# A change to a kernel

A Trainium2 kernel in raw Bass. Each change is traced through the code before it is run; then its result is given, and at the end why.

## The inputs

From the reference program:

~~~python
D_MODEL = 1024
BATCH = 1
SEQ = 256
DEPTH = 2
N_MEM = 256
XA_HEADS = 4
XA_HD = D_MODEL // XA_HEADS
W_A = D_MODEL
H_A = 8
HD_A = W_A // H_A
CONV_A = 4
C_RG = 8.0
W_B = D_MODEL // 2
POOL_WINDOWS = (2, 4, 8, 16)
G_B = len(POOL_WINDOWS)
HD_B = W_B // G_B
IN_AB = 2 * W_A + W_B
OUT_AB = W_A + W_B
CONV_C = 31
D_FF = 3 * D_MODEL
CONV_F = 3
EPS = 1e-6
N_EVEN = (DEPTH + 1) // 2
N_ODD = DEPTH // 2
DEPTH_2 = 1
HEAD_DIM = 64
BLOCK = 128
DIL_PATTERNS = ((128, 1), (512, 4), (2048, 16))
N_DIL_GROUPS = 3
DIL_HEADS_PER_GROUP = 8
DIL_HEADS = N_DIL_GROUPS * DIL_HEADS_PER_GROUP
DIL_WIDTH = DIL_HEADS * HEAD_DIM
DIL_MERGED = DIL_HEADS_PER_GROUP * HEAD_DIM
SWA_WINDOW = 128
SWA_Q_HEADS = 16
SWA_KV_HEADS = 2
SWA_Q_WIDTH = SWA_Q_HEADS * HEAD_DIM
SWA_KV_WIDTH = SWA_KV_HEADS * HEAD_DIM
IN_WIDTHS = (DIL_WIDTH, DIL_WIDTH, DIL_WIDTH, SWA_Q_WIDTH, SWA_KV_WIDTH, SWA_KV_WIDTH, D_MODEL, D_MODEL)
IN_WIDTH = sum(IN_WIDTHS)
MOE_GROUPS = 4
EXPERTS_PER_GROUP = 8
def setup_inputs(seed=0):
    out = dict(first_inputs(seed))
    for name, value in second_inputs(seed + 1).items():
        if name != "x":
            out[name + "_2"] = value
    return out
def setup_inputs(seed=0):
    import zlib
    import numpy as np
    out = dict(_drawn_inputs(seed))
    spreads = {}
    factors = {'a_gate_x_b': 8.0,
     'a_gate_a_b': 8.0,
     'c_norm': 8.501,
     'c_b_pw1': 14.597,
     'c_ln_b': 7.907,
     'c_b_pw2': 2.7,
     'xa_norm': 8.0,
     'xa_mem_norm': 6.512,
     'f_dw_b': 8.106,
     'b_group_2': 8.0,
     'b_router_2': 2.939,
     'c_dw_b': 8.0,
     'c_ln_g': 3.129}
    for name, (base, spread) in spreads.items():
        noise = np.random.default_rng([zlib.crc32(name.encode()), seed]).standard_normal(out[name].shape)
        drawn = base * np.exp(spread * noise) if base else spread * noise
        out[name] = __import__('jax').numpy.asarray(drawn.astype(out[name].dtype))
    for name, factor in factors.items():
        out[name] = (out[name] * factor).astype(out[name].dtype)
    return out
~~~

## The kernel

This version passes the check below. Parts that the changes do not touch are left out, as marked.

~~~python
from contextlib import ExitStack, contextmanager
import numpy as np
import concourse.bass as bass
from concourse import mybir
F32 = mybir.dt.float32
F32R = mybir.dt.float32r
ACT = mybir.ActivationFunctionType
ALU = mybir.AluOpType
AX = mybir.AxisListType
P = 128
T = 256
TT = T // P
D = 1024
KC = D // P
SLAB = 1024
# ... lines 16 to 19 left out
NE = 32
# ... lines 21 to 24 left out
CONV_A, CONV_C, CONV_F = 4, 31, 3
# ... lines 26 to 29 left out
POOLS = (2, 4, 8, 16)
RAW = 12
HALF = RAW // 2
RING = 32
SPLIT = 4
# ... lines 35 to 41 stand in the diff
for _name, _k in PHASES:
    S0[_name] = _n
    _n += _k
# ... lines 45 to 51 left out
C0, _n = {}, 0
for _name, _k in COLS:
    C0[_name] = _n
    _n += _k
NCOL = _n
USES, USE0 = [], {}
def _uses(name, who):
    USE0[name] = len(USES)
    USES.extend(who)
# ... lines 61 to 76 left out
    return 3 * min(m, 4) + max(m - 4, 0)
FILLS = [[("win", n) for n in range(46 + 3 * m, 49 + 3 * m)] for m in range(4)]
FILLS += [[("win", n) for n in range(58, 62)], [("brd", 0), ("brd", 1)], [("brd", 2), ("brd", 3)]]
# ... lines 80 to 87 stand in the diff
_uses("pw1", "v" * 16)
_uses("k1", "v" * 8)
_uses("v1", "v" * 4)
_uses("q1", "v" * 8)
# ... lines 92 to 102 left out
NORMS = {n: i for i, n in enumerate(
# ... lines 104 to 115 left out
def glu_slab(base, J, kind, j):
    if kind == "d":
        return base + (6 + 3 * j if j <= J - 3 else 3 * J - (J - j))
# ... lines 119 to 127 stand in the diff
def fills_of(s):
    if s < SHORT0:
        return s // RAW + 1
# ... lines 131 to 144 left out
class At:
    def __init__(self, base, step=0, i=None):
        self.base, self.step, self.i = base, step, i
    def __add__(self, k):
        return At(self.base + k, self.step, self.i)
    def of(self, f):
        a = f(self.base)
        if self.i is None:
            return a
        return self.i * (f(self.base + self.step) - a) + a
class Program:
    def __init__(self, eng, chain):
        self.eng, self.chain, self.count, self.last, self.before = eng, chain, {}, None, []
    def done(self, ins, sem=None):
        sem = self.chain if sem is None else sem
        if self.last is not None:
            self.before = self.before[-1:] + [(self.last, self.count[self.last.name])]
        ins.then_inc(sem, 1)
        base, k = self.count.get(sem.name, (None, 0))
        self.count[sem.name] = (base, k + 1)
        self.last = sem
    def fence(self, back=0):
        if self.last is not None:
            sem, (base, k) = self.before[-back] if back else (self.last, self.count[self.last.name])
            self.eng.wait_ge(sem, k if base is None else base + k)
# ... lines 170 to 172 left out
        before = {s.name: self.count.get(s.name, (None, 0))[1] for s in raised}
# ... lines 174 to 182 left out
        self.last = last
def program(nc, stream, cols_in, konst_in, masks_in, x_in, mem_in, router_in, out):
    ctx = ExitStack()
    with ctx:
        first_free = (nc.sbuf_base + 63) // 64 * 64
        def sb(name, where, at_kb, shape, dt=F32):
            return nc.alloc_sbuf_tensor_at(name, shape, dt, offset=first_free + OFF[where] + int(at_kb * KB))
        sems = {}
        def S(name):
            if name not in sems:
                sems[name] = ctx.enter_context(nc.semaphore(name))
            return sems[name]
# ... lines 195 to 198 left out
        ah = sb("ah", "ah", 0, [P, KC, T], F32R)
        al = sb("al", "al", 0, [P, KC, T], F32R)
        mh = sb("mh", "mh", 0, [P, KC, T], F32R)
# ... lines 202 to 208 stand in the diff
        inv = sb("inv_count", "konst", 0.5, [P, 4, T])
        masks = sb("masks", "konst", 0.5, [P, 4, 3 * P])
        q_t = sb("q_t", "arena", 0, [P, KC, T])
        sq = sb("sq", "arena", 0, [P, KC, T])
# ... lines 213 to 219 stand in the diff
        hpad = sb("hpad", "arena", 24, [P, KC, T + CONV_C - 1])
        tap = sb("tap_products", "arena", 42, [P, 4, T])
        cv = sb("cv", "arena", 34, [P, KC, T])
        gpad = sb("gpad", "arena", 24, [P, 2, T + 2])
# ... lines 224 to 261 left out
        gates = sb("gates", "konst", 2.75, [P, TT, NE])
# ... lines 263 to 270 left out
        diag = sb("diag", "tmp", 4.5, [P, TT, P])
        rstd_b = sb("rstd_b", "tmp", 5.5, [P, T])
        sm = sb("small", "tmp", 6.5, [P, 128])
        ms, rcol, mhalf = sm[:, 0:2], sm[:, 2:4], sm[:, 4:6]
        nmax, den, rec, esink = sm[:, 6:8], sm[:, 8:10], sm[:, 10:12], sm[:, 12:14]
        sp8, n4sp, p4sp, hbx, hba, hbc = (sm[:, 16 + 8 * n:24 + 8 * n] for n in range(6))
        nsink = sm[:, 64:80]
        nmax4, den4, rec4, esink4 = (sm[:, 112 + 4 * n:116 + 4 * n] for n in range(4))
        lam_a, lam_e, lam_z, lam_q = (sm[:, 80 + 8 * n:88 + 8 * n] for n in range(4))
        mem_rstd = sb("mem_rstd", "memr", 0, [P, T])
        pw = [ctx.enter_context(nc.psum_tensor(f"pw{n}", [P, 512], F32)) for n in range(4)]
        acc = [ctx.enter_context(nc.psum_tensor(f"acc{n}", [P, 512], F32)) for n in range(4)]
        def acc_of(n):
            return acc[n // 2][:, (n % 2) * T:(n % 2) * T + T]
        def col(name, n=0, step=0, i=None):
            if i is None:
                return cols[:, C0[name] + n:C0[name] + n + 1]
            return cols[:, bass.ds(i * step + (C0[name] + n), 1)]
# ... lines 289 to 292 left out
        empty_v, empty_a = S("bank_emptied_vector"), S("bank_emptied_scalar")
        acc_full, acc_out = S("sum_full"), S("sum_taken")
        sq_ready, stat_full, ms_ready = S("squares"), S("sums_full"), S("mean_square")
        rstd_ready, diag_ready, bc_full = S("rstd_column"), S("diagonal"), S("spread_full")
        rstd_b_ready = S("rstd_spread")
        pair_hi, pair_lo = S("a_hi"), S("a_lo")
# ... lines 299 to 309 left out
        def wait_slab(eng, s):
            eng.wait_ge(slab_done, s.of(lambda n: n + 1))
        def wait_emptied(eng, u):
            eng.wait_ge(empty_v if USES[u] == "v" else empty_a, emptied(u))
        def wait_acc(eng, phase, n):
# ... lines 315 to 317 left out
            else:
                wait_slab(eng, At(S0[phase] + dict(PHASES)[phase] - 1))
# ... lines 320 to 433 left out
        def _(act):
            A = Program(act, S("scalar_chain"))
            def split(s):
                if s.base >= S0["moe"] or is_conv(s.base):
                    return
                wait_raw(act, s)
                if S0["v1"] <= s.base < S0["v1"] + SPLIT:
                    wait_slab(act, s + -(SPLIT + CW))
                elif s.base >= SPLIT:
                    wait_slab(act, s + -SPLIT)
                A.done(act.activation(wh[:, s.base % SPLIT, :], raw[:, slot_of(s.base), :], ACT.Copy), w_hi)
            def squares(src, ready, gain=None, name=None):
                for c in range(KC):
                    ready(c)
                    A.done(act.activation(sq[:, c, :], src[:, c, :], ACT.Square), sq_ready)
                    if gain is not None:
# ... lines 450 to 464 stand in the diff
            A.fence()
            A.done(act.activation(lam_e, lam_a, ACT.Exp, scale=-1.0), S("decay_exp"))
            def mem_hi(l, c):
# ... lines 468 to 493 stand in the diff
                    A.fence()
                    A.done(act.activation(t[h % 2][:], pw[u % 4][:, 0:T], ACT.Tanh, bias=hbx[:, h:h + 1], scale=0.5))
                    A.done(act.activation(t[2 + h % 2][:], pw[u % 4][:, T:2 * T], ACT.Tanh, bias=hba[:, h:h + 1],
                                          scale=0.5), empty_a)
                    A.fence()
                    A.done(act.activation(a_t[:, h, :], t[2 + h % 2][:], ACT.Exp, bias=n4sp[:, h:h + 1],
# ... lines 500 to 515 stand in the diff
                    split(At(S0[phase] + n + AHEAD))
            def cross(l):
                name, n_u = f"x{l}", USE0[f"x{l}"]
                for h in range(XH + 1):
                    if h < XH:
                        for qt in range(TT):
                            r, b = 2 * h + qt, pw[(n_u + x_score(h) + qt) % 4]
                            act.wait_ge(S("cross_max"), 2 * XH * l + r + 1)
                            A.done(act.activation(prob[:, h % 2, qt, :], b[:, 0:T], ACT.Exp,
                                                  bias=nmax[:, qt:qt + 1], accum_out=den[:, qt:qt + 1]), empty_a)
# ... lines 526 to 564 left out
            squares(x, lambda c: wait_new_x(act, "about", c), "xa_norm0")
            act.dma_start(mem1[:], mem_in).then_inc(S("mem_again"), 16)
# ... lines 567 to 572 left out
            squares(x, lambda c: wait_new_x(act, "wo0", c), "f_norm0")
            glu("f0", FJ)
            squares(x, lambda c: wait_new_x(act, "f0", c), "c_norm")
            def glu_tanh(c):
                wait_emptied(act, USE0["pw1"] + 2 * c + 1)
# ... lines 578 to 625 left out
            squares(x, lambda c: wait_new_x(act, "pw2", c), "xa_norm1")
# ... lines 627 to 629 left out
            squares(x, lambda c: wait_new_x(act, "wo1", c), "f_norm1")
            glu("f1", FJ)
            squares(x, lambda c: wait_new_x(act, "f1", c))
            squares(x, lambda c: act.wait_ge(S("x_normed"), c + 1), "g_mix")
# ... lines 634 to 694 left out
            squares(x, lambda c: wait_new_x(act, "wout", c))
            act.wait_ge(rstd_ready, NORMS["moe"] + 1)
# ... lines 697 to 765 left out
            squares(x, lambda c: wait_new_x(act, "moe", c))
        @block.gpsimd
        def _(pool):
            G = Program(pool, S("pool_chain"))
            def split(s):
                if s.base >= S0["moe"] or is_conv(s.base) or s.base % 2 == 0:
                    return
                pool.wait_ge(w_hi, s.of(lambda n: split_no(n) + 1))
                G.done(pool.tensor_tensor(wl[:, s.base % SPLIT, :], raw[:, slot_of(s.base), :],
                                          wh[:, s.base % SPLIT, :].bitcast(F32), ALU.subtract), w_lo_p)
            def splits(s, n):
                for k in range(n):
                    split(At(s + k + AHEAD))
            def rstd(name):
                pool.wait_ge(ms_ready, NORMS[name] + 1)
# ... lines 781 to 789 stand in the diff
                    rstd("mem")
                if n in (7, 10, 13, 16):
                    g = (n - 7) // 3
                    wait_emptied(pool, USE0["abin"] + g)
                    src = z[:, 16 + g, :]
                    for j in range(g + 1):
                        d, dst = 1 << j, t[2 + j % 2][:]
                        G.fence()
                        G.done(pool.tensor_copy(dst[:, 0:d], src[:, 0:d]))
                        G.done(pool.tensor_tensor(dst[:, d:T], src[:, d:T], src[:, 0:T - d], ALU.add))
                        src = dst
                    G.fence()
# ... lines 802 to 815 stand in the diff
                split(At(S0["q0"] + n + AHEAD))
                if n == 3:
                    pool.wait_ge(S("mem_again"), 16)
                    pool.wait_ge(rstd_b_ready, NORMS["mem"] + 1)
# ... lines 820 to 874 left out
        def _(dve):
            V = Program(dve, S("vector_chain"))
            def split(s):
                if s.base >= S0["moe"] or is_conv(s.base) or s.base % 2 == 1:
                    return
                dve.wait_ge(w_hi, s.of(lambda n: split_no(n) + 1))
                V.done(dve.tensor_tensor(wl[:, s.base % SPLIT, :], raw[:, slot_of(s.base), :],
                                         wh[:, s.base % SPLIT, :].bitcast(F32), ALU.subtract), w_lo_v)
            def splits(s, n):
                for k in range(n):
                    split(At(s + k + AHEAD))
            def norm_mean(name, bank=0):
# ... lines 887 to 897 stand in the diff
                V.fence()
            def pair_lo_parts(pair, gain):
                for c in range(KC):
                    dve.wait_ge(pair_hi, KC * PAIRS[pair] + c + 1)
                    V.done(dve.scalar_tensor_tensor(al[:, c, :], x[:, c, :], col(gain, c),
                                                    ah[:, c, :].bitcast(F32), ALU.mult, ALU.subtract), pair_lo)
            def take_sums(phase, bias=None):
# ... lines 905 to 915 left out
            def col_out(name, n, dst, scale=None, by=None, slab=None):
# ... lines 917 to 921 left out
                elif scale is None:
                    ins = dve.tensor_tensor(dst, b, by, ALU.mult)
                else:
                    ins = dve.scalar_tensor_tensor(dst, b, scale, by, ALU.mult, ALU.mult)
                V.done(ins, empty_v)
# ... lines 927 to 1035 stand in the diff
                    u = USE0[name] + 2 * half + q
                    V.done(dve.tensor_copy(v_m[:, q, half * 512:half * 512 + 512], pw[u % 4][:, :]), empty_v)
            for n in range(8):
                split(At(S0["about"] + n + AHEAD))
                dve.wait_ge(S("root"), 1)
                V.fence()
                V.done(dve.tensor_tensor(xr[:, n, :], xr[:, n, :], z[:, 8 + n, :], ALU.mult))
                V.fence()
                V.done(dve.tensor_tensor_scan(z[:, 8 + n, :], a_t[:, n, :], xr[:, n, :], 0.0, ALU.mult, ALU.add))
                V.fence()
                dve.wait_ge(S("gate_gelu"), n + 1)
                V.done(dve.tensor_tensor(xr[:, n, :], z[:, 8 + n, :], z[:, n, :], ALU.mult), S("ya_ready"))
                dve.wait_ge(S("ya_hi"), n + 1)
                V.done(dve.tensor_tensor(yl[:, n, :], xr[:, n, :], yh[:, n, :].bitcast(F32), ALU.subtract),
                       S("ya_lo"))
            splits(S0["about"] + 8, 4)
            take_sums("about")
            def normed_pair(name, pair, gain):
                pair_lo_parts(pair, gain)
                norm_mean(name)
            def queries(l):
                for n in range(8):
                    split(At(S0[f"q{l}"] + n + AHEAD))
# ... lines 1059 to 1171 left out
                            V.done(dve.scalar_tensor_tensor(hpad[:, c, CONV_C - 1:], ta, col("c_b_pw1", c), tb,
                                                            ALU.add, ALU.mult), S("glu_out"))
# ... lines 1174 to 1369 left out
            dve.wait_ge(rstd_ready, NORMS["moe"] + 1)
# ... lines 1371 to 1476 left out
        def _(pe):
            def tile3(dst, s, n, hi, lo, start, stop, **kw):
                w = slice(n * P, n * P + P)
                pe.matmul(dst, wh[:, s.base % SPLIT, w], hi, start=start, stop=False, **kw)
                pe.matmul(dst, wl[:, s.base % SPLIT, w], hi, start=False, stop=False, **kw)
                return pe.matmul(dst, wh[:, s.base % SPLIT, w], lo, start=False, stop=stop, **kw)
            def norm_sums(name, src, ready, bank):
# ... lines 1484 to 1488 left out
                last.then_inc(stat_full, 1)
            def sq_sums(name, bank=0):
                norm_sums(name, sq, lambda c: pe.wait_ge(sq_ready, KC * NORMS[name] + c + 1), bank)
            def norm_spread(name, bank=0):
                pe.wait_ge(diag_ready, TT * spread_no(name))
                for q in range(TT):
                    last = pe.matmul(acc[bank][:, T + q * P:T + q * P + P], ones[:], diag[:, q, :], start=True, stop=True)
                last.then_inc(bc_full, 1)
            def drain(u):
                for who, sem in (("v", empty_v), ("a", empty_a)):
                    if u and emptied(u - 1, who):
                        pe.wait_ge(sem, emptied(u - 1, who))
            def col_slab(s, u, hi, lo, wait_n=None, first_ready=None):
                wait_split(pe, s)
                if wait_n is not None:
                    pe.wait_ge(empty_v, wait_n)
                for k in range(KC):
                    if first_ready is not None:
                        first_ready(k)
                    last = tile3(pw[u % 4][:, 0:T], s, k, hi[:, k, :], lo[:, k, :], k == 0, k == KC - 1)
                last.then_inc(slab_done, 1)
# ... lines 1510 to 1531 left out
            def row_phase(name, order, ready, norm):
                if ACCS[name]:
                    pe.wait_ge(acc_out, KC * ACCS[name])
                if norm is not None:
                    pe.wait_ge(rstd_b_ready, NORMS[norm] + 1)
# ... lines 1537 to 1539 left out
            def pair_ready(pair):
                return lambda k: pe.wait_ge(pair_lo, KC * PAIRS[pair] + k + 1)
# ... lines 1542 to 1552 left out
            def values(s0, u0, hi, lo, half, hook=None):
                for q in range(TT):
                    wait_emptied(pe, u0 + 2 * half + q - 4)
# ... lines 1556 to 1559 left out
            def conv(hook):
                drain(USE0["v1"])
                pe.wait_ge(acc_out, KC * ACCS["pw2"])
                pe.wait_ge(rstd_b_ready, NORMS["c"] + 1)
# ... lines 1564 to 1638 left out
            def glu(name, J, pair, hook=None):
                base, u0 = S0[name], USE0[name]
                v0 = emptied(u0 - 1, "v")
                drain(u0)
                def bank_free(j, jj, kind):
                    if j < 2:
                        return
                    pe.wait_ge(empty_v, (jj + -2).of(lambda n: v0 + 2 * n + (1 if kind == "g" else 2)))
# ... lines 1647 to 1649 left out
                def step(j, i=None):
# ... lines 1651 to 1658 left out
                    if j >= 2:
                        if j == 2:
                            pe.wait_ge(acc_out, KC * ACCS[name])
                            pe.wait_ge(rstd_b_ready, NORMS[name] + 1)
# ... lines 1663 to 1668 left out
                        step(j, i)
                for j in range(rest, J):
                    step(j)
# ... lines 1672 to 1712 stand in the diff
                return lambda k=1: norm_spread(name) if k == 1 else None
            def cross_layer(l):
                sq_sums(f"xa{l}")
                col_phase(f"q{l}", 8, ah, al, pair_ready(f"q{l}"), spread_hook(f"xa{l}"))
                cross(l)
                row_phase(f"wo{l}", range(8),
                          lambda k: wait_emptied(pe, USE0[f"x{l}"] + x_turn(k // 2) + 2), f"xa{l}")
# ... lines 1720 to 1724 left out
            col_phase("k1", 8, mh, ml, lambda k: pe.wait_ge(S("m_lo"), KC + k + 1))
# ... lines 1726 to 1741 left out
            for q in range(TT):
                wait_emptied(pe, u + q - 4)
                dst, slot, tk = pw[(u + q) % 4][:, 0:P], s.base % SPLIT, slice(q * P, q * P + P)
# ... lines 1745 to 1770 left out
            def scores(m, g):
# ... lines 1772 to 1778 left out
                for qt in range(TT):
                    for e in range(2):
                        qc, kc, half = heads_at(kind, heads_of(m)[e], g)
# ... lines 1782 to 1810 left out
            drain(USE0["win"] + 41)
            pe.wait_ge(acc_out, KC * ACCS["brd"])
            pe.wait_ge(rstd_b_ready, NORMS["mix"] + 1)
# ... lines 1814 to 2026 left out
def _col_slabs(w):
    k, n = w.shape
    return w.reshape(k // P, P, n // P, P).transpose(2, 1, 0, 3).reshape(n // P, P, SLAB)
def _row_slabs(w):
    return w.reshape(-1, P, SLAB)
def _value_slabs(w):
    return w.reshape(4, 2, P, -1, 512).transpose(3, 0, 2, 1, 4).reshape(-1, P, SLAB)
# ... lines 2034 to 2057 left out
def _layout(i):
    a = {k: np.asarray(v) for k, v in i.items()}
    w_in = a["ab_w_in"][0]
    gates = np.zeros((4, P, SLAB), np.float32)
    for n in range(4):
        for e in range(2):
# ... lines 2064 to 2071 stand in the diff
    at = np.cumsum([0, 1536, 1536, 1536, 1024, 128, 128, 1024, 1024])
    qd, kd, vd, qs, ks, vs, gd, gs = (w2[:, at[n]:at[n + 1]] for n in range(8))
    qs = qs.reshape(D, 2, 8, 64).transpose(0, 2, 1, 3).reshape(D, D)
    win = [_col_slabs(qd), _col_slabs(kd), _col_slabs(qs), _value_slabs(vd), _col_slabs(ks), _col_slabs(vs),
           _col_slabs(gd), _col_slabs(gs)]
    br_swa = a["w_br_swa_2"][0].reshape(2, 8, 64, D).transpose(1, 0, 2, 3).reshape(D, D)
    about = _row_slabs(a["ab_w_out"][0])[[8, 9, 10, 11, 0, 1, 2, 3, 4, 5, 6, 7]]
    def ffn(l):
        up = _col_slabs(a["f_w_up"][l])
# ... lines 2081 to 2087 stand in the diff
             _row_slabs(a["w_out_2"][0]), experts]
    stream = np.concatenate(parts)
    assert stream.shape == (NSLAB, P, SLAB), stream.shape
    rows = np.broadcast_to
    cols = {"ab_norm": _channels(a["ab_norm"][0]), "a_conv_w": _taps(a["a_conv_w"][0]),
# ... lines 2093 to 2111 left out
    inv = np.stack([1.0 / np.minimum(tok + 1, w) for w in POOLS]).reshape(1, -1)
# ... lines 2113 to 2140 left out
~~~

## The check

Each version is built for the chip and then run in the instruction-level simulator with its race detector on. The run must end, and the outputs must be finite and agree with the reference within bounds. A version can fail by a data race, a semaphore race, a deadlock, NaN or inf, wrong values, a read of memory that it has not written, or a refusal by the build. The simulator fills memory that was never written with NaN and refuses most reads of bytes that still belong to an earlier tile.

## Change 1, to the kernel above

~~~diff
--- before.py
+++ after.py
@@ -35,7 +35,7 @@
 AHEAD = 3
 SLOPES_DIL = [2.0 ** (-8.0 * (h + 1) / 24) for h in range(24)]
 SLOPES_SWA = [2.0 ** (-8.0 * (h + 1) / 16) for h in range(16)]
-PHASES = [("abin", 20), ("k0", 8), ("gv", 12), ("about", 12), ("q0", 8), ("wo0", 8),
+PHASES = [("abin", 20), ("gk", 12), ("v0", 8), ("about", 12), ("q0", 8), ("wo0", 8),
           ("f0", 3 * FJ), ("pw1", 16), ("k1", 8), ("cw", CW), ("v1", 8), ("pw2", 8), ("q1", 8), ("wo1", 8),
           ("f1", 3 * FJ), ("win", 62), ("brd", 4), ("brs", 8), ("wout", 8), ("moe", EXPERT * NE)]
 S0, _n = {}, 0
@@ -80,8 +80,8 @@
 FILLS += [[("brs", n)] for n in range(6)] + [[("brs", 6), ("brs", 7)]]
 FILLS[NH], FILLS[NH + 1:] = FILLS[NH] + FILLS[NH + 1], []
 _uses("abin", "v" * 20)
-_uses("k0", "v" * 8)
-_uses("gates", "aav" * 4)
+_uses("gk", "aavvv" * 4)
+_uses("v0", "vv")
 _uses("q0", "v" * 8)
 _uses("x0", _attn_uses(XH))
 _uses("f0", "vv" * FJ)
@@ -119,9 +119,10 @@
     g = 2 * j if j < 2 else 4 + 3 * (j - 2)
     return base + g + (kind == "u")
 def gate_slab(n):
-    return S0["gv"] + 3 * n
-def v0_slab(k):
-    return S0["gv"] + 3 * (k // 2) + 1 + k % 2
+    return S0["gk"] + 3 * n
+def k0_slab(j):
+    return S0["gk"] + 3 * (j // 2) + 1 + j % 2
+TAP_AT = [6, 8, 9, 11, 13, 15, 16, 18]
 SHORT0, SHORT1 = -(-S0["win"] // RAW) * RAW, S0["moe"] // RAW * RAW
 def slot_of(s):
     return s % (HALF if SHORT0 <= s < SHORT1 else RAW)
@@ -202,7 +203,7 @@
         ml = sb("ml", "ml", 0, [P, KC, T], F32R)
         yh = sb("yh", "yh", 0, [P, 12, T], F32R)
         yl = sb("yl", "yl", 0, [P, 12, T], F32R)
-        mem = sb("mem_t", "yh", 4, [P, KC, T])
+        mem = sb("mem_t", "arena", 16, [P, KC, T])
         mem1 = sb("mem_t1", "arena", 34, [P, KC, T])
         cols = sb("cols", "cols", 0, [P, NCOL])
         ident = sb("ident", "konst", 0, [P, P])
@@ -213,7 +214,7 @@
         k_t = sb("k_t", "arena", 8, [P, KC, T])
         v_m = sb("v_m", "arena", 16, [P, TT, D])
         z = sb("z", "arena", 24, [P, 20, T])
-        xr = sb("xr", "ah", 0, [P, KC, T])
+        xr = sb("xr", "arena", 0, [P, KC, T])
         a_t = sb("a_t", "al", 0, [P, KC, T])
         pt = sb("pt", "arena", 24, [P, 2, TT, T])
         prob = sb("prob", "arena", 28, [P, 2, TT, T])
@@ -450,15 +451,24 @@
                         A.done(act.activation(ah[:, c, :], src[:, c, :], ACT.Copy, scale=col(gain, c)), pair_hi)
             act.dma_start(cols[:], cols_in).then_inc(S("cols_in"), 16)
             act.dma_start(ident[:], konst_in[:, 0:P]).then_inc(S("const_in"), 16)
-            act.dma_start(inv[:], konst_in[:, P:P + 4 * T].rearrange("p (g t) -> p g t", g=4)) \
-                .then_inc(S("const_in"), 16)
-            act.dma_start(mem[:], mem_in).then_inc(S("mem_in"), 16)
+            act.wait_ge(S("constants"), 1)
+            A.done(act.activation(sm[:, 127:128], mhalf[:, 0:1], ACT.Square))
             act.wait_ge(S("cols_in"), 16)
             act.wait_ge(S("x_in"), 16)
-            squares(x, lambda c: None, "ab_norm")
-            for s in range(AHEAD):
-                split(At(s))
-            act.wait_ge(S("mem_in"), 16)
+            def pair_hi_part(c):
+                A.done(act.activation(ah[:, c, :], x[:, c, :], ACT.Copy, scale=col("ab_norm", c)), pair_hi)
+            pair_hi_part(0)
+            pair_hi_part(1)
+            split(At(0))
+            for c in range(2, KC):
+                pair_hi_part(c)
+            act.dma_start(inv[:], konst_in[:, P:P + 4 * T].rearrange("p (g t) -> p g t", g=4)) \
+                .then_inc(S("mem_in"), 16)
+            act.dma_start(mem[:], mem_in).then_inc(S("mem_in"), 16)
+            split(At(1))
+            squares(x, lambda c: None)
+            split(At(2))
+            act.wait_ge(S("mem_in"), 32)
             act.wait_ge(stat_full, 1)
             squares(mem, lambda c: None)
             A.done(act.activation(lam_a, cols[:, C0["a_lambda"]:C0["a_lambda"] + 8], ACT.Abs))
@@ -468,26 +478,39 @@
                 act.wait_ge(S("mem_normed"), KC * l + c + 1)
                 src = mem1 if l else mem
                 A.done(act.activation(mh[:, c, :], src[:, c, :], ACT.Copy, scale=col(f"mem_norm{l}", c)), S("m_hi"))
+            def gelu(h):
+                wait_emptied(act, USE0["abin"] + 12 + h)
+                A.done(act.activation(z[:, h, :], z[:, h, :], ACT.Gelu_apprx_tanh), S("gate_gelu"))
             for n in range(20):
                 split(At(S0["abin"] + n + AHEAD))
-                if n == 9:
-                    for c in range(KC):
-                        mem_hi(0, c)
-                if 12 <= n:
-                    wait_emptied(act, USE0["abin"] + 4 + n - 12)
-                    A.done(act.activation(z[:, n - 12, :], z[:, n - 12, :], ACT.Gelu_apprx_tanh), S("gate_gelu"))
-            for n in range(8):
-                split(At(S0["k0"] + n + AHEAD))
-                act.wait_ge(S("xr_ready"), n + 1)
-                A.done(act.activation(yh[:, n, :], xr[:, n, :], ACT.Copy), S("xr_hi"))
-                if n >= 4:
-                    act.wait_ge(S("pooled"), n - 3)
-                    A.done(act.activation(yh[:, 4 + n, :], z[:, 12 + n, :], ACT.Copy), S("pooled_hi"))
+                if n == 5:
+                    act.wait_ge(stat_full, 2)
+                if n + 1 in TAP_AT:
+                    h = TAP_AT.index(n + 1)
+                    wait_emptied(act, USE0["abin"] + 4 + h)
+                    A.done(act.activation(xr[:, h, :], z[:, 8 + h, :], ACT.Identity, bias=col("a_conv_b", h),
+                                          scale=col("a_conv_w", h * CONV_A + CONV_A - 1)), S("xr_first"))
+                if n - 1 in TAP_AT:
+                    h = TAP_AT.index(n - 1)
+                    act.wait_ge(S("xr_ready"), h + 1)
+                    A.done(act.activation(yh[:, h, :], xr[:, h, :], ACT.Copy), S("xr_hi"))
+                if 8 <= n < 12:
+                    mem_hi(0, 2 * n - 16)
+                    mem_hi(0, 2 * n - 15)
+                if n in (9, 12, 15, 18):
+                    g = n // 3 - 3
+                    act.wait_ge(S("pooled"), g + 1)
+                    A.done(act.activation(yh[:, 8 + g, :], z[:, 16 + g, :], ACT.Copy), S("pooled_hi"))
+                if n >= 14:
+                    gelu(n - 14)
             act.wait_ge(S("decay"), 1)
             for n in range(4):
                 split(At(gate_slab(n) + AHEAD))
+                if n == 0:
+                    gelu(6)
+                    gelu(7)
                 for h in (2 * n, 2 * n + 1):
-                    u = USE0["gates"] + 3 * n + h % 2
+                    u = USE0["gk"] + 5 * n + h % 2
                     act.wait_ge(S("gate_products"), h + 1)
                     if h >= 2:
                         act.wait_ge(S("root_in"), h - 1)
@@ -500,16 +523,19 @@
                                           scale=n4sp[:, h:h + 1]))
                     A.done(act.activation(z[:, 8 + h, :], t[2 + h % 2][:], ACT.Tanh, bias=p4sp[:, h:h + 1],
                                           scale=p4sp[:, h:h + 1]), S("gates_through"))
-                split(At(v0_slab(2 * n) + AHEAD))
-                wait_emptied(act, USE0["gates"] + 3 * n + 2)
+                    split(At(k0_slab(h) + AHEAD))
+                wait_emptied(act, USE0["gk"] + 5 * n + 2)
                 A.done(act.activation(yh[:, 8 + n, :], z[:, 16 + n, :], ACT.Copy), S("yb_hi"))
-                split(At(v0_slab(2 * n + 1) + AHEAD))
+            split(At(S0["v0"] + AHEAD))
             act.wait_ge(S("root_in"), 8)
             A.done(act.activation(z[:, 8:16, :], z[:, 8:16, :], ACT.Sqrt, scale=0.25), S("root"))
             for n in range(8):
-                split(At(S0["about"] + n + AHEAD))
+                if n < 7:
+                    split(At(S0["v0"] + n + 1 + AHEAD))
                 act.wait_ge(S("ya_ready"), n + 1)
                 A.done(act.activation(yh[:, n, :], xr[:, n, :], ACT.Copy), S("ya_hi"))
+            for n in range(8):
+                split(At(S0["about"] + n + AHEAD))
             act.dma_start(masks[:], masks_in).then_inc(S("masks_in"), 16)
             def row_splits(phase):
                 for n in range(dict(PHASES)[phase]):
@@ -781,9 +807,10 @@
                 G.fence()
                 G.done(pool.tensor_tensor(rcol, ms, mhalf, ALU.pow), rstd_ready)
             pool.wait_ge(S("constants"), 1)
-            rstd("ab")
             for s in range(AHEAD):
                 split(At(s))
+            rstd("ab")
+            pool.wait_ge(S("mem_in"), 32)
             for n in range(20):
                 split(At(S0["abin"] + n + AHEAD))
                 if n == 4:
@@ -802,14 +829,13 @@
                     G.done(pool.tensor_tensor(src, src, inv[:, g, :], ALU.mult))
                     G.fence()
                     G.done(pool.tensor_tensor(z[:, 16 + g, :], src, z[:, 16 + g, :], ALU.subtract), S("pooled"))
-            splits(S0["k0"], 8)
-            for n in range(4):
-                split(At(gate_slab(n) + AHEAD))
-                pool.wait_ge(S("pooled_hi"), n + 1)
-                G.done(pool.tensor_tensor(yl[:, 8 + n, :], z[:, 16 + n, :], yh[:, 8 + n, :].bitcast(F32),
-                                          ALU.subtract), S("pooled_lo"))
-                split(At(v0_slab(2 * n) + AHEAD))
-                split(At(v0_slab(2 * n + 1) + AHEAD))
+                if n in (10, 13, 16, 19):
+                    g = (n - 10) // 3
+                    pool.wait_ge(S("pooled_hi"), g + 1)
+                    G.done(pool.tensor_tensor(yl[:, 8 + g, :], z[:, 16 + g, :], yh[:, 8 + g, :].bitcast(F32),
+                                              ALU.subtract), S("pooled_lo"))
+            splits(S0["gk"], 12)
+            splits(S0["v0"], 8)
             splits(S0["about"], 12)
             rstd("xa0")
             for n in range(KC):
@@ -887,11 +913,15 @@
                 dve.wait_ge(stat_full, NORMS[name] + 1)
                 V.fence()
                 V.done(dve.tensor_scalar(ms, acc[bank][:, 0:2], 1.0 / D, EPS, ALU.mult, ALU.add), ms_ready)
-            def norm_spread(name, dst, bank=0):
+            def norm_diag(name):
                 dve.wait_ge(rstd_ready, NORMS[name] + 1)
                 V.fence()
                 for q in range(TT):
                     V.done(dve.tensor_scalar(diag[:, q, :], ident[:], rcol[:, q:q + 1], None, ALU.mult), diag_ready)
+            def norm_spread(name, dst, bank=0):
+                norm_diag(name)
+                norm_take(name, dst, bank)
+            def norm_take(name, dst, bank=0):
                 dve.wait_ge(bc_full, spread_no(name))
                 V.fence()
                 V.done(dve.tensor_copy(dst, acc[bank][:, T:2 * T]), rstd_b_ready)
@@ -927,109 +957,152 @@
             dve.memset(ones[:], 1.0).then_inc(S("ones"), 1)
             V.done(dve.memset(mhalf, -0.5), S("constants"))
             dve.wait_ge(S("cols_in"), 16)
-            dve.wait_ge(S("const_in"), 32)
             dve.wait_ge(S("x_in"), 16)
-            pair_lo_parts("abin", "ab_norm")
-            for s in range(AHEAD):
-                split(At(s))
+            def pair_lo_part(c):
+                dve.wait_ge(pair_hi, c + 1)
+                V.done(dve.scalar_tensor_tensor(al[:, c, :], x[:, c, :], col("ab_norm", c), ah[:, c, :].bitcast(F32),
+                                                ALU.mult, ALU.subtract), pair_lo)
+            pair_lo_part(0)
+            pair_lo_part(1)
+            split(At(0))
+            for c in range(2, KC):
+                pair_lo_part(c)
+            split(At(2))
             norm_mean("ab")
-            dve.wait_ge(S("decay_exp"), 1)
+            dve.wait_ge(S("const_in"), 16)
             lam = cols[:, C0["a_lambda"]:C0["a_lambda"] + 8]
-            V.done(dve.tensor_scalar(lam_z, lam_e, 2.0, None, ALU.add))
-            V.fence()
-            V.done(dve.reciprocal(lam_z, lam_z))
-            V.fence()
-            V.done(dve.tensor_tensor(lam_z, lam_z, lam_e, ALU.mult))
-            V.fence()
-            V.done(dve.tensor_tensor(lam_q, lam_z, lam_z, ALU.mult))
-            V.done(dve.memset(sp8, 1.0 / 19))
-            for k in range(8, -1, -1):
-                V.fence()
-                V.done(dve.tensor_tensor(sp8, sp8, lam_q, ALU.mult))
-                V.fence()
-                V.done(dve.tensor_scalar(sp8, sp8, 1.0 / (2 * k + 1), None, ALU.add))
-            V.fence()
-            V.done(dve.scalar_tensor_tensor(sp8, sp8, 2.0, lam_z, ALU.mult, ALU.mult))
-            V.done(dve.tensor_scalar(lam_q, lam, -1.0, 0.0, ALU.mult, ALU.max))
-            V.fence()
-            V.done(dve.tensor_tensor(sp8, sp8, lam_q, ALU.add))
-            V.fence()
-            V.done(dve.tensor_scalar(n4sp, sp8, -4.0, None, ALU.mult))
-            V.done(dve.tensor_scalar(p4sp, sp8, 4.0, None, ALU.mult))
-            V.done(dve.tensor_scalar(hbx, cols[:, C0["a_gate_x_b"]:C0["a_gate_x_b"] + 8], 0.5, None, ALU.mult))
-            V.done(dve.tensor_scalar(hba, cols[:, C0["a_gate_a_b"]:C0["a_gate_a_b"] + 8], 0.5, None, ALU.mult))
-            V.done(dve.tensor_scalar(hbc, cols[:, C0["c_b_pw1"] + 8:C0["c_b_pw1"] + 16], 0.5, None, ALU.mult))
-            V.done(dve.tensor_scalar(nsink, cols[:, C0["sinks"]:C0["sinks"] + 16], -1.0, None, ALU.mult), S("decay"))
-            norm_spread("ab", rstd_b[:])
+            def decay(part):
+                if part == 0:
+                    dve.wait_ge(S("decay_exp"), 1)
+                    V.done(dve.tensor_scalar(lam_z, lam_e, 2.0, None, ALU.add))
+                    V.fence()
+                    V.done(dve.reciprocal(lam_z, lam_z))
+                    V.fence()
+                    V.done(dve.tensor_tensor(lam_z, lam_z, lam_e, ALU.mult))
+                    V.fence()
+                    V.done(dve.tensor_tensor(lam_q, lam_z, lam_z, ALU.mult))
+                    V.done(dve.memset(sp8, 1.0 / 19))
+                for k in ((8, 7, 6), (5, 4, 3), (2, 1, 0))[part]:
+                    V.fence()
+                    V.done(dve.tensor_tensor(sp8, sp8, lam_q, ALU.mult))
+                    V.fence()
+                    V.done(dve.tensor_scalar(sp8, sp8, 1.0 / (2 * k + 1), None, ALU.add))
+                if part == 2:
+                    V.fence()
+                    V.done(dve.scalar_tensor_tensor(sp8, sp8, 2.0, lam_z, ALU.mult, ALU.mult))
+                    V.done(dve.tensor_scalar(lam_q, lam, -1.0, 0.0, ALU.mult, ALU.max))
+                    V.fence()
+                    V.done(dve.tensor_tensor(sp8, sp8, lam_q, ALU.add))
+                    V.fence()
+                    V.done(dve.tensor_scalar(n4sp, sp8, -4.0, None, ALU.mult))
+                    V.done(dve.tensor_scalar(p4sp, sp8, 4.0, None, ALU.mult))
+                    V.done(dve.tensor_scalar(hbx, cols[:, C0["a_gate_x_b"]:C0["a_gate_x_b"] + 8], 0.5, None, ALU.mult))
+                    V.done(dve.tensor_scalar(hba, cols[:, C0["a_gate_a_b"]:C0["a_gate_a_b"] + 8], 0.5, None, ALU.mult))
+                    V.done(dve.tensor_scalar(hbc, cols[:, C0["c_b_pw1"] + 8:C0["c_b_pw1"] + 16], 0.5, None, ALU.mult))
+                    V.done(dve.tensor_scalar(nsink, cols[:, C0["sinks"]:C0["sinks"] + 16], -1.0, None, ALU.mult),
+                           S("decay"))
             def mem_lo(l, c):
                 dve.wait_ge(S("m_hi"), KC * l + c + 1)
                 src = mem1 if l else mem
                 V.done(dve.scalar_tensor_tensor(ml[:, c, :], src[:, c, :], col(f"mem_norm{l}", c),
                                                 mh[:, c, :].bitcast(F32), ALU.mult, ALU.subtract), S("m_lo"))
+            def xr_taps(h):
+                dve.wait_ge(S("xr_first"), h + 1)
+                for k in range(1, CONV_A):
+                    V.fence()
+                    V.done(dve.scalar_tensor_tensor(xr[:, h, k:T], z[:, 8 + h, 0:T - k],
+                                                    col("a_conv_w", h * CONV_A + CONV_A - 1 - k), xr[:, h, k:T],
+                                                    ALU.mult, ALU.add), S("xr_ready") if k == CONV_A - 1 else None)
+            def xr_lo(h):
+                dve.wait_ge(S("xr_hi"), h + 1)
+                V.done(dve.tensor_tensor(yl[:, h, :], xr[:, h, :], yh[:, h, :].bitcast(F32), ALU.subtract),
+                       S("xr_lo"))
+            def slab_out(s, u, dst):
+                wait_slab(dve, At(s))
+                V.done(dve.tensor_copy(dst, pw[u % 4][:, 0:T]), empty_v)
             for n in range(20):
                 split(At(S0["abin"] + n + AHEAD))
+                if n == 1:
+                    norm_spread("ab", rstd_b[:])
+                for k in ([0, 1] if n == 1 else [n] if n else []):
+                    col_out("abin", k, z[:, 16 + k if k < 4 else 4 + k if k < 12 else k - 12, :], by=rstd_b[:])
+                if n in (2, 3, 4):
+                    decay(n - 2)
                 if n == 4:
                     norm_mean("mem")
-                if n == 7:
-                    norm_spread("mem", mem_rstd[:])
-                    V.fence()
-                    for c in range(KC):
+                if n == 5:
+                    norm_diag("mem")
+                if n == 6:
+                    norm_take("mem", mem_rstd[:])
+                if 6 <= n < 10:
+                    for c in (2 * n - 12, 2 * n - 11):
                         V.done(dve.tensor_tensor(mem[:, c, :], mem[:, c, :], mem_rstd[:], ALU.mult), S("mem_normed"))
-                if n >= 11 and n < 19:
-                    mem_lo(0, n - 11)
-                col_out("abin", n, z[:, (n - 4) % 20, :], by=rstd_b[:])
-            def xr_tap(n, k, between):
-                w, lag = col("a_conv_w", n * CONV_A + CONV_A - 1 - k), k
-                V.fence(1 if between else 0)
-                if k == 0:
-                    V.done(dve.tensor_scalar(xr[:, n, :], z[:, 8 + n, :], w, col("a_conv_b", n), ALU.mult, ALU.add))
-                else:
-                    V.done(dve.scalar_tensor_tensor(xr[:, n, lag:T], z[:, 8 + n, 0:T - lag], w, xr[:, n, lag:T],
-                                                    ALU.mult, ALU.add), S("xr_ready") if k == CONV_A - 1 else None)
-            def xr_lo(n):
-                dve.wait_ge(S("xr_hi"), n + 1)
-                V.done(dve.tensor_tensor(yl[:, n, :], xr[:, n, :], yh[:, n, :].bitcast(F32), ALU.subtract),
-                       S("xr_lo"))
-            for n in range(8):
-                s = At(S0["k0"] + n + AHEAD)
-                xr_tap(n, 0, False)
-                split(s)
-                xr_tap(n, 1, s.base % 2 == 0)
-                col_out("k0", n, k_t[:, n, :])
-                xr_tap(n, 2, True)
-                if n:
-                    xr_lo(n - 1)
-                xr_tap(n, 3, n > 0)
-            xr_lo(7)
+                if n in TAP_AT:
+                    xr_taps(TAP_AT.index(n))
+                if n - 2 in TAP_AT:
+                    xr_lo(TAP_AT.index(n - 2))
+                if n in (10, 12, 14, 17):
+                    c = 2 * (10, 12, 14, 17).index(n)
+                    mem_lo(0, c)
+                    mem_lo(0, c + 1)
             def v0_out(half):
-                wait_slab(dve, At(v0_slab(4 * half + 3)))
+                wait_slab(dve, At(S0["v0"] + 4 * half + 3))
                 for q in range(TT):
-                    V.done(dve.tensor_copy(v_m[:, q, half * 512:half * 512 + 512], acc[2 * (1 - half) + q][:, :]),
-                           S("v0_out"))
+                    if half:
+                        V.done(dve.tensor_copy(v_m[:, q, 512:1024], pw[(USE0["v0"] + q) % 4][:, :]), empty_v)
+                    else:
+                        V.done(dve.tensor_copy(v_m[:, q, 0:512], acc[2 + q][:, :]), S("v0_out"))
+            def root_input(h):
+                dve.wait_ge(S("gates_through"), h + 1)
+                V.fence()
+                V.done(dve.tensor_tensor(diag[:].rearrange("p a b -> p (a b)"), a_t[:, h, :], a_t[:, h, :],
+                                         ALU.mult))
+                V.fence()
+                V.done(dve.scalar_tensor_tensor(z[:, 8 + h, :], diag[:].rearrange("p a b -> p (a b)"), 1.0,
+                                                z[:, 8 + h, :], ALU.add, ALU.mult))
+                V.done(dve.scalar_tensor_tensor(xr[:, h, :], t[h % 2][:], 1.0, xr[:, h, :], ALU.add, ALU.mult),
+                       S("root_in"))
             for n in range(4):
                 split(At(gate_slab(n) + AHEAD))
-                if n == 3:
-                    v0_out(0)
-                for h in (2 * n, 2 * n + 1):
-                    dve.wait_ge(S("gates_through"), h + 1)
-                    V.fence()
-                    V.done(dve.tensor_tensor(diag[:].rearrange("p a b -> p (a b)"), a_t[:, h, :], a_t[:, h, :],
-                                             ALU.mult))
-                    V.fence()
-                    V.done(dve.scalar_tensor_tensor(z[:, 8 + h, :], diag[:].rearrange("p a b -> p (a b)"), 1.0,
-                                                    z[:, 8 + h, :], ALU.add, ALU.mult))
-                    V.done(dve.scalar_tensor_tensor(xr[:, h, :], t[h % 2][:], 1.0, xr[:, h, :], ALU.add, ALU.mult),
-                           S("root_in"))
-                u = USE0["gates"] + 3 * n + 2
+                if n == 0:
+                    xr_lo(7)
+                u = USE0["gk"] + 5 * n
                 wait_slab(dve, At(gate_slab(n)))
-                V.done(dve.tensor_scalar(z[:, 16 + n, :], pw[u % 4][:, 0:T], col("b_group_b", n), col("b_scale", n),
-                                         ALU.add, ALU.mult), empty_v)
+                V.done(dve.tensor_scalar(z[:, 16 + n, :], pw[(u + 2) % 4][:, 0:T], col("b_group_b", n),
+                                         col("b_scale", n), ALU.add, ALU.mult), empty_v)
+                root_input(2 * n)
+                slab_out(k0_slab(2 * n), u + 3, k_t[:, 2 * n, :])
+                split(At(k0_slab(2 * n) + AHEAD))
+                root_input(2 * n + 1)
                 dve.wait_ge(S("yb_hi"), n + 1)
                 V.done(dve.tensor_tensor(yl[:, 8 + n, :], z[:, 16 + n, :], yh[:, 8 + n, :].bitcast(F32),
                                          ALU.subtract), S("yb_lo"))
-                split(At(v0_slab(2 * n) + AHEAD))
-                split(At(v0_slab(2 * n + 1) + AHEAD))
+                split(At(k0_slab(2 * n + 1) + AHEAD))
+                slab_out(k0_slab(2 * n + 1), u + 4, k_t[:, 2 * n + 1, :])
+            def ya_lo(n):
+                dve.wait_ge(S("ya_hi"), n + 1)
+                V.done(dve.tensor_tensor(yl[:, n, :], xr[:, n, :], yh[:, n, :].bitcast(F32), ALU.subtract),
+                       S("ya_lo"))
+            split(At(S0["v0"] + AHEAD))
+            for n in range(8):
+                if n < 7:
+                    split(At(S0["v0"] + n + 1 + AHEAD))
+                dve.wait_ge(S("root"), 1)
+                V.fence()
+                V.done(dve.tensor_tensor(xr[:, n, :], xr[:, n, :], z[:, 8 + n, :], ALU.mult))
+                V.fence()
+                V.done(dve.tensor_tensor_scan(z[:, 8 + n, :], a_t[:, n, :], xr[:, n, :], 0.0, ALU.mult, ALU.add))
+                V.fence()
+                dve.wait_ge(S("gate_gelu"), n + 1)
+                V.done(dve.tensor_tensor(xr[:, n, :], z[:, 8 + n, :], z[:, n, :], ALU.mult), S("ya_ready"))
+                if n:
+                    ya_lo(n - 1)
+                if n == 4:
+                    v0_out(0)
+            ya_lo(7)
             v0_out(1)
+            splits(S0["about"], 12)
+            take_sums("about")
             def values_out(name, half):
                 wait_slab(dve, At(S0[name] + 4 * half + 3))
                 for q in range(TT):
@@ -1672,41 +1745,45 @@
                 for j in (J - 2, J - 1):
                     row(j, At(j), At(glu_slab(base, J, "d", j)), last=(j == J - 1))
             pe.wait_ge(S("ones"), 1)
-            sq_sums("ab")
             def abin_hook(k):
+                if k == 0:
+                    sq_sums("ab")
                 if k == 1:
                     norm_spread("ab")
-                if k == 2:
-                    sq_sums_mem()
+                if k == 3:
+                    pe.wait_ge(rstd_b_ready, NORMS["ab"] + 1)
+                    sq_sums("mem")
                 if k == 6:
                     norm_spread("mem")
-            def sq_sums_mem():
-                pe.wait_ge(rstd_b_ready, NORMS["ab"] + 1)
-                sq_sums("mem")
             col_phase("abin", 20, ah, al, pair_ready("abin"), abin_hook, straight=8)
-            col_phase("k0", 8, mh, ml, lambda k: pe.wait_ge(S("m_lo"), k + 1))
             for n in range(4):
-                s = At(gate_slab(n))
+                s, u = At(gate_slab(n)), USE0["gk"] + 5 * n
                 wait_split(pe, s)
                 for e in range(2):
-                    h, u = 2 * n + e, USE0["gates"] + 3 * n + e
-                    wait_emptied(pe, u - 4)
+                    h = 2 * n + e
+                    wait_emptied(pe, u + e - 4)
                     pe.wait_ge(S("xr_lo"), h + 1)
                     for g in range(2):
-                        last = tile3(pw[u % 4][:, g * T:g * T + T], s, 2 * e + g, yh[:, h, :], yl[:, h, :],
+                        last = tile3(pw[(u + e) % 4][:, g * T:g * T + T], s, 2 * e + g, yh[:, h, :], yl[:, h, :],
                                      True, True)
                     last.then_inc(S("gate_products"), 1)
-                u = USE0["gates"] + 3 * n + 2
-                wait_emptied(pe, u - 4)
+                wait_emptied(pe, u + 2 - 4)
                 pe.wait_ge(S("pooled_lo"), n + 1)
-                tile3(pw[u % 4][:, 0:T], s, 4, yh[:, 8 + n, :], yl[:, 8 + n, :], True, True) \
+                tile3(pw[(u + 2) % 4][:, 0:T], s, 4, yh[:, 8 + n, :], yl[:, 8 + n, :], True, True) \
                     .then_inc(slab_done, 1)
-                if n == 0:
-                    pe.wait_ge(rstd_b_ready, NORMS["mem"] + 1)
-                half = n // 2
-                for kk in (2 * (n % 2), 2 * (n % 2) + 1):
-                    value_slab(At(v0_slab(2 * n + kk % 2)), kk, [acc[2 * (1 - half) + q] for q in range(TT)], mh, ml)
-            pe.wait_ge(S("v0_out"), 2 * TT)
+                for j in (2 * n, 2 * n + 1):
+                    wait_emptied(pe, u + 3 + j % 2 - 4)
+                    col_slab(At(k0_slab(j)), u + 3 + j % 2, mh, ml, None,
+                             None if j else lambda k: pe.wait_ge(S("m_lo"), k + 1))
+            pe.wait_ge(rstd_b_ready, NORMS["mem"] + 1)
+            for half in range(2):
+                if half:
+                    for q in range(TT):
+                        wait_emptied(pe, USE0["v0"] + q - 4)
+                banks = [pw[(USE0["v0"] + q) % 4] if half else acc[2 + q] for q in range(TT)]
+                for kk in range(4):
+                    value_slab(At(S0["v0"] + 4 * half + kk), kk, banks, mh, ml)
+            pe.wait_ge(S("v0_out"), TT)
             row_phase("about", [8, 9, 10, 11, 0, 1, 2, 3, 4, 5, 6, 7],
                       lambda k: pe.wait_ge(S("yb_lo"), k - 7) if k >= 8 else pe.wait_ge(S("ya_lo"), k + 1), "mem")
             def spread_hook(name):
@@ -2064,8 +2141,8 @@
             gates[n, :, (2 * e) * P:(2 * e + 1) * P] = a["a_gate_x_w"][0, 2 * n + e]
             gates[n, :, (2 * e + 1) * P:(2 * e + 2) * P] = a["a_gate_a_w"][0, 2 * n + e]
         gates[n, :, 4 * P:5 * P] = a["b_group_w"][0, n]
-    gates_values = np.concatenate([gates[:, None], _value_slabs(a["xa_wv"][0]).reshape(4, 2, P, SLAB)], 1)
-    gates_values = gates_values.reshape(12, P, SLAB)
+    gates_keys = np.concatenate([gates[:, None], _col_slabs(a["xa_wk"][0]).reshape(4, 2, P, SLAB)], 1)
+    gates_keys = gates_keys.reshape(12, P, SLAB)
     pw1 = _col_slabs(a["c_w_pw1"][0])
     pw1 = np.stack([pw1[:8], pw1[8:]], 1).reshape(16, P, SLAB)
     w2 = a["w_in_2"][0]
@@ -2081,7 +2158,8 @@
         return _glu_slabs(up[:FJ], up[FJ:], _row_slabs(a["f_w_down"][l]), FJ)
     both = np.concatenate([a["w_e_gate_2"][0], a["w_e_up_2"][0]], 2).reshape(NE, KC, P, SLAB)
     experts = np.concatenate([both, a["w_e_down_2"][0].reshape(NE, DE // P, P, SLAB)], 1).reshape(-1, P, SLAB)
-    parts = [_col_slabs(np.concatenate([w_in[:, 2 * D:], w_in[:, :2 * D]], 1)), _col_slabs(a["xa_wk"][0]), gates_values, about,
+    parts = [_col_slabs(np.concatenate([w_in[:, 2 * D:], w_in[:, D:2 * D], w_in[:, :D]], 1)), gates_keys,
+             _value_slabs(a["xa_wv"][0]), about,
              _col_slabs(a["xa_wq"][0]), _row_slabs(a["xa_wo"][0]), ffn(0), pw1, _col_slabs(a["xa_wk"][1]),
              _conv_slabs(a["c_dw_w"][0]), _value_slabs(a["xa_wv"][1]), _row_slabs(_swapped(a["c_w_pw2"][0])), _col_slabs(a["xa_wq"][1]),
              _row_slabs(a["xa_wo"][1]), ffn(1), *win, _row_slabs(a["w_br_dil_2"][0]), _row_slabs(br_swa),
~~~

### Trace

1. The hunks in order.
   - Phases: `gk` takes slabs 20-31, `v0` 32-39, `about` 40-51.
   - Uses: `"aavvv" * 4` and `"vv"`.
   - Slab helpers: `k0_slab` and `TAP_AT` arrive.
   - Tiles: `mem_t` moves from yh to arena 16, `xr` from ah to arena 0.
   - ScalarE start: DMAs reordered, `inv` now counted in `mem_in`.
   - ScalarE abin, gate and value loops: taps, gelu, splits.
   - GpSimd: splits, `pooled_lo` inside abin.
   - VectorE helpers: `norm_diag`, `norm_take`.
   - VectorE body, old 927-1035: abin, gk, then a new v0 block containing the root/scan work, `splits(S0["about"], 12)` and `take_sums("about")`.
   - TensorE: new order. Host: packing of `gates_keys` and of the abin columns.

2. Packing against destinations. The host order is B (4 slabs), `w_in[:, D:2 * D]` (8), `w_in[:, :D]` (8). `col_out` sends k=0 to z[16], k=4 to z[8], k=11 to z[15], k=12 to z[0], k=19 to z[7]. The old map `(n - 4) % 20` also put the first D columns at z[0..7] and the second at z[8..15]. The layouts agree.

3. Does `xr` at arena 0 hit `sq` at arena 0 during abin? At n=5 ScalarE runs `act.wait_ge(stat_full, 2)` before the first tap write. Count 2 comes after TensorE has read the mem squares, so that use closes. `mem` (arena 16-24) overlaps `v_m`, but `v0_out(0)` runs after VectorE's own `mem_lo(0, 7)`, which waited `m_hi` 8. z begins at 24, so it does not touch mem.

4. DMA counts. `inv` and `mem` each add 16 to `mem_in`; ScalarE and GpSimd both wait for 32, the full total. `const_in` carries `ident` alone, and VectorE waits 16 before `norm_diag`. The Trainium skill, "DMA: Bandwidth & Descriptors", says only the full count means that all data landed, and both waits meet that.

5. Can the abin tap chain deadlock? ScalarE n=5 gives `xr_first` 1 after abin column 4, VectorE n=6 gives `xr_ready` 1, ScalarE n=7 gives `xr_hi` 1, VectorE n=8 runs `xr_lo(0)`. Middle trip h=4: ScalarE n=12, VectorE 13, ScalarE 14, VectorE 15. Last trip h=7: ScalarE n=17, VectorE 18, ScalarE 19, then `xr_lo(7)` in the gate loop. Pooled g=0: GpSimd n=7, ScalarE n=9, GpSimd n=10; g=3: 16, 18, 19. Every wait points backwards, so there is no cycle.

6. Banks in gk. USE0["gk"]=20. For n=0 the uses 20, 21 are ScalarE's and 22, 23, 24 VectorE's, on banks 0, 1, 2, 3, 0. The key slab j=1 waits for use 20, emptied by ScalarE after h=0. For n=1, u=25 waits for 21, 22, 23, 24 and 25 in turn. VectorE empties 22, 23, 24 in that order. n=3 uses 35-39, and v0's second half uses 40 and 41 after waiting for 36 and 37. The counts fit.

7. Splits in gk and v0. `gate_slab(3) + 3`=32, `k0_slab(6) + 3`=33, `k0_slab(7) + 3`=34, then `S0["v0"] + AHEAD`=35, and the loop covers 36-42. VectorE's `splits(S0["about"], 12)` covers 43-54, taking the even ones 44, 46, 48, 50, 52, 54. ScalarE's printed loop covers 43-50; its remaining splits stand in left-out lines that the diff does not change.

8. What becomes of VectorE's former about block? The hunk `@@ -927,109 +957,152 @@` covers old lines 927-1035 and ends at `for q in range(TT):` inside `values_out`. The kernel prints straight after it, from old 1036 on, the end of `values_out` and then `for n in range(8): split(At(S0["about"] + n + AHEAD))`, `dve.wait_ge(S("root"), 1)`, the xr product, the scan, `ya_ready`, `ya_lo`, `splits(S0["about"] + 8, 4)` and `take_sums("about")`. The next hunk is -1672/+1745, an offset of 73, equal to the +30 before this hunk plus 152-109=43. Nothing between is removed. Both blocks therefore run on VectorE.

9. The second run by hand. The new block ends with `take_sums("about")`. In the old block, n=0: `split(At(43))` is odd and returns; `root` is already 1; VectorE writes `xr[:, 0, :]` in place at arena 0. n=1: `split(At(44))` waits for a `w_hi` count that was reached long before, reads raw slot 44%12=8 and wh slot 0, and writes wl slot 0 again. n=7: the ya_hi wait for 8 was met by the first run, so `yl[:, 7, :]` is written without any new ordering.

10. Does anything order these accesses with the other engines? The first `take_sums` frees ScalarE through `wait_new_x(act, "about", c)`, and `squares` then writes `sq[:, c, :]` at arena 0, which TensorE reads in `sq_sums("xa0")`. VectorE's second `xr[:, 0, :]` write covers the bytes of `sq[:, 0, :]`. Its waits are on `root` and `gate_gelu`, both met earlier, and on VectorE's own last increment. No wait names `sq_ready`, `stat_full` or a later slab. The Trainium skill, "Trainium Architecture — The Big Picture", says the engines are independent and unsynchronised access to one memory is a real hazard. The suspicion is confirmed on every schedule.

11. Further results of the duplicate. The repeated wl writes for 44-54 can meet TensorE's reads and slot refills, and the extra `w_lo_v` and `acc_out` increments let later waits pass early. Even if the timing happened to be kind, the second sum would spoil values. These follow after, or beside, the arena conflict.

12. Weighing. The bank counts, tap chain, DMA waits and packing closed. The leftover about block is certain to run and makes unordered accesses to arena 0 and wl right after the first about sum. The race detector should report that before any output comparison; wrong values or a hang would be later effects. The forecast is a data race.

Verdict before the run: it fails with a data race (chance of passing: 4 in 100).

### Result

The version failed with a data race.

~~~text
RaceCondition: Single-core race (core 0)
READ(xr_70) without proper synchronization with prior op WRITE(sq_66) which is Activation instruction #169, but this READ is only synchronized with Activation instructions through #168.
Prior Instruction I-2086 : ACT Activation wait:S[sum_taken]>=1 out=[dt.float32@sq_66_set:[[2048, 128], [1, 256]]] in=[dt.float32@x_res_52_set:[[2048, 128], [1, 256]], 0, 1, 0] func=ActivationFunctionType.Square  update:S[squares]++1
Current Instruction I-5043 : DVE TensorTensor wait:S[sum_taken]>=8 out=[dt.float32@xr_70_set:[[2048, 128], [1, 256]]] in=[dt.float32@xr_70_set:[[2048, 128], [1, 256]], dt.float32@z_69_set+2048:[[5120, 128], [1, 256]]] op=AluOpType.mult  update:S[vector_chain]++1
~~~

## Trying a fix

Steps 8 to 10 found it: the message's READ(xr_70), I-5043, is the leftover loop's product after `sum_taken>=8`; sq_66's write, I-2086, needs only `sum_taken>=1`. Waits cannot mend duplicated arithmetic, so the repair must delete the old loop, its `splits` and its `take_sums`.

~~~diff
--- before.py
+++ after.py
@@ -1109,19 +1109,4 @@
                     u = USE0[name] + 2 * half + q
                     V.done(dve.tensor_copy(v_m[:, q, half * 512:half * 512 + 512], pw[u % 4][:, :]), empty_v)
-            for n in range(8):
-                split(At(S0["about"] + n + AHEAD))
-                dve.wait_ge(S("root"), 1)
-                V.fence()
-                V.done(dve.tensor_tensor(xr[:, n, :], xr[:, n, :], z[:, 8 + n, :], ALU.mult))
-                V.fence()
-                V.done(dve.tensor_tensor_scan(z[:, 8 + n, :], a_t[:, n, :], xr[:, n, :], 0.0, ALU.mult, ALU.add))
-                V.fence()
-                dve.wait_ge(S("gate_gelu"), n + 1)
-                V.done(dve.tensor_tensor(xr[:, n, :], z[:, 8 + n, :], z[:, n, :], ALU.mult), S("ya_ready"))
-                dve.wait_ge(S("ya_hi"), n + 1)
-                V.done(dve.tensor_tensor(yl[:, n, :], xr[:, n, :], yh[:, n, :].bitcast(F32), ALU.subtract),
-                       S("ya_lo"))
-            splits(S0["about"] + 8, 4)
-            take_sums("about")
             def normed_pair(name, pair, gain):
                 pair_lo_parts(pair, gain)
~~~

One about block remains, so every `xr` access on VectorE precedes the `sum_taken` increments that release the squares, and `ya_ready`, `ya_lo`, `w_lo_v` and `sum_taken` are raised once per item. The remaining `splits(S0["about"], 12)` still covers 43 to 54. The risk is a second fault in the reordered abin or gk work that the race hid; the bank, split and tap orders recounted from printed lines close, so a pass is likely. Chance of passing: 86 in 100.

The patched version passed the check.

The run confirms the cause and the forecast: with the leftover loop, its `splits` and its `take_sums` deleted, the check passes. That cures the fault, since the repeated work itself is gone and no wait was added. It gives up nothing of the change, and the check reports no other fault. The reordered abin and gk hunks passed together, none alone. The patched version was not run on a chip.

## Why change 1 failed

When two engines touch the same bytes and at least one of them writes, waits must order the two accesses: the later one must wait, directly or through other waits, for a count that includes the earlier one. Here VectorE's wait on its own `sum_taken` count does not cover ScalarE's write of `sq`, as the message reports. The Trainium skill, "Trainium Architecture — The Big Picture", calls unsynchronised concurrent access a real hazard.

Before the change `xr` lay in `ah`, apart from `sq`, and one about block ran, ahead of the sums that release the squares. The leftover product also overwrites `sq`, which TensorE reads for `xa0`, so a chip's results would likely be wrong too (not run).

The trace in hindsight. The verdict before the run was right. Step 8 decided it: the hunk ranges show that the old block stays. Step 10 then named the pair in the message, `sq` under `xr`; it stressed the write, while the report names the read of the same product.

The result bears out steps 8 and 10. Step 11's effects on `wl`, on `w_lo_v` and `acc_out` counts and on values were not seen in a run, and the patched version has none of their causes, because the block is gone. On `wl` itself, steps 11 and 12 go further than the printed lines: the leftover writes come after the about sums are taken, and `col_slab` lets TensorE read slab 52 only after a `pair_lo` count that VectorE raises after the leftover block. The refill of the raw slots that those splits read remains a possible conflict. Step 7 leaned on left-out ScalarE splits, and the patched version supports it in the simulator.

To carry over. When a change moves a block to another place, use the hunk ranges to confirm that the old copy is removed, and check a surviving copy against every tile that shares its bytes, above all one moved in the same change.
